# A change to a kernel

A Trainium2 kernel in raw Bass. Each change is traced through the code before it is run; then its result is given, and at the end why.

## The inputs

From the reference program:

~~~python
D_MODEL = 2048
BATCH = 1
SEQ = 256
DEPTH = 1
CHUNK = 64
D_MIX = D_MODEL
D_A = D_MIX // 2
D_B = D_MIX // 4
D_C = D_MIX - D_A - D_B
CONV_A = 3
GMLP_BLOCK = 128
HEADS_B = 4
HEAD_DIM_B = D_B // HEADS_B
CONV_C = 31
D_IN = 3 * D_A + 2 * D_B + 2 * D_C
N_EXPERTS = 32
N_GROUPS = 8
EXPERTS_PER_GROUP = N_EXPERTS // N_GROUPS
TOP_K = 2
D_EXPERT = D_MODEL // 4
MOE_BLOCK = 256
LN_EPS = 1e-5
DEEPNORM_ALPHA = (2 * DEPTH) ** 0.25
DEEPNORM_BETA = (8 * DEPTH) ** -0.25
kernel_name = "hybrid_conv_gmlp_conformer_grouped_moe_deepnorm"
_drawn_inputs = setup_inputs
def setup_inputs(seed: int = 0) -> dict:
    key = jax.random.key(seed)
    ks = jax.random.split(key, 24)
    L, D, E, F = DEPTH, D_MODEL, N_EXPERTS, D_EXPERT
    nrm = lambda k, shape, scale: jax.random.normal(k, shape, jnp.float32) * scale
    return {
        "x": nrm(ks[0], (BATCH, SEQ, D), 1.0),
        "ln_in_g": 1.0 + nrm(ks[1], (D,), 0.02),
        "ln_in_b": nrm(ks[2], (D,), 0.02),
        "w_in": nrm(ks[3], (L, D, D_IN), D ** -0.5),
        "conv_a": nrm(ks[4], (L, CONV_A, D_A), CONV_A ** -0.5),
        "gate_ws": nrm(ks[5], (L, HEADS_B, GMLP_BLOCK, GMLP_BLOCK), GMLP_BLOCK ** -0.5),
        "gate_bs": 1.0 + nrm(ks[6], (L, HEADS_B, GMLP_BLOCK), 0.1),
        "ln_v_g": 1.0 + nrm(ks[7], (L, D_B), 0.02),
        "ln_v_b": nrm(ks[8], (L, D_B), 0.02),
        "conv_c": nrm(ks[9], (L, CONV_C, D_C), CONV_C ** -0.5),
        "conv_c_b": nrm(ks[10], (L, D_C), 0.02),
        "ln_c_g": 1.0 + nrm(ks[11], (L, D_C), 0.02),
        "ln_c_b": nrm(ks[12], (L, D_C), 0.02),
        "w_out": nrm(ks[13], (L, D_MIX, D), DEEPNORM_BETA * D_MIX ** -0.5),
        "ln1_g": 1.0 + nrm(ks[14], (L, D), 0.02),
        "ln1_b": nrm(ks[15], (L, D), 0.02),
        "w_router": nrm(ks[16], (D, E), D ** -0.5),
        "b_router": nrm(ks[17], (E,), 0.01),
        "w1": nrm(ks[18], (L, E, D, F), D ** -0.5),
        "w3": nrm(ks[19], (L, E, D, F), D ** -0.5),
        "w2": nrm(ks[20], (L, E, F, D), DEEPNORM_BETA * F ** -0.5),
        "ln2_g": 1.0 + nrm(ks[21], (L, D), 0.02),
        "ln2_b": nrm(ks[22], (L, D), 0.02),
    }
def setup_inputs(seed=0):
    import zlib
    import numpy as np
    out = dict(_drawn_inputs(seed))
    spreads = {}
    factors = {'ln_v_g': 8.0,
     'ln_v_b': 14.447,
     'conv_c_b': 3.38,
     'ln_c_g': 13.762,
     'ln_c_b': 8.0,
     'ln2_g': 7.641,
     'ln2_b': 7.818}
    for name, (base, spread) in spreads.items():
        noise = np.random.default_rng([zlib.crc32(name.encode()), seed]).standard_normal(out[name].shape)
        drawn = base * np.exp(spread * noise) if base else spread * noise
        out[name] = __import__('jax').numpy.asarray(drawn.astype(out[name].dtype))
    for name, factor in factors.items():
        out[name] = (out[name] * factor).astype(out[name].dtype)
    return out
~~~

## The kernel

This version passes the check below. Parts that the changes do not touch are left out, as marked.

~~~python
from contextlib import ExitStack
import concourse.bass as bass
from concourse import mybir
P = 128
F32 = mybir.dt.float32
F32R = mybir.dt.float32r
I32 = mybir.dt.int32
ALU = mybir.AluOpType
ACT = mybir.ActivationFunctionType
AX_X = mybir.AxisListType.X
EPS = 1e-5
ALPHA = 2.0 ** 0.25
FAR = 1e30
def hybrid_layer(nc, x, ln_in_g, ln_in_b, w_in, conv_a, gate_ws, gate_bs, ln_v_g, ln_v_b,
                 conv_c, conv_c_b, ln_c_g, ln_c_b, w_out, ln1_g, ln1_b, w_router, b_router,
                 w1, w3, w2, ln2_g, ln2_b, out):
    _, SEQ, D = x.shape
    TT = SEQ // P
    KT = D // P
    TAPS_A, D_A = conv_a.shape[1:]
    TAPS_C, D_C = conv_c.shape[1:]
# ... lines 22 to 27 left out
    CW = 512
    CT = CW // P
    NG, GE = 8, 4
    CAP = 64
    BLOCKS = SEQ // CAP
# ... lines 33 to 40 left out
    HALF = KT // 2
    SPLIT_FILLS = 32
    COMBINED = (4, 2)
# ... lines 44 to 47 left out
    PAD_A, PAD_C = TAPS_A - 1, TAPS_C - 1
    assert TT == 2 and BLK == P and D_A == 2 * CW and D_B == D_C == CW and HEADS == CT
    assert TWO * STEP_UNITS % SLOTS == 0 and PAIRS % TWO == 0
    UNIT = 4
    UNITS = KT // UNIT
    U_LEN = UNIT * CW
    UNIT_FLOATS = 2 * U_LEN
    assert UNIT_FLOATS == HALF * CW == TT * D
    N_UNITS = N_MIX * UNITS
    SPLITS = 3
    PRODUCTS = ((0, 0), (0, 1), (1, 0))
    GROUPS = KT // 4
# ... lines 60 to 66 left out
    assert len(in_cols) == N_IN
    with ExitStack() as ctx:
        def sb(name, shape, dt=F32):
            return ctx.enter_context(nc.sbuf_tensor(name, shape, dt))
        def sem(name):
            return ctx.enter_context(nc.semaphore(name))
        def aligned():
            return (nc.sbuf_base + 31) // 32 * 32
        ring_at = aligned()
# ... lines 76 to 79 left out
        c_at = aligned()
        area_c = sb("area_c", [P, KT, SEQ])
        d_at = aligned()
        area_d = sb("area_d", [P, KT, SEQ])
        area_g = sb("area_g", [P, 2, D])
        psum = ctx.enter_context(nc.psum_tensor("psum", [P, 8, CW], F32))
        raw_bytes = 4 * 2 * UNIT_FLOATS
        w_high = [nc.alloc_sbuf_tensor_at(f"w_high{b}", [P, UNIT, CW], F32R, offset=ring_at + raw_bytes + 4 * U_LEN * b)
                  for b in range(SPLITS)]
        w_low = [nc.alloc_sbuf_tensor_at(f"w_low{q}", [P, UNIT, CW], F32R, offset=ring_at + 4 * U_LEN * q)
                 for q in range(UNITS)]
# ... lines 91 to 96 stand in the diff
        flat_a = area_a[:].rearrange("p t d -> p (t d)")
        flat_g = area_g[:].rearrange("p t d -> p (t d)")
        def quarter(flat, n):
            return flat[:, n * CT * SEQ:(n + 1) * CT * SEQ]
        plain = quarter(flat_a, 0).rearrange("p (c s) -> p c s", c=CT)
        sigm = quarter(flat_a, 1).rearrange("p (c s) -> p c s", c=CT)
        work = quarter(flat_a, 2).rearrange("p (c s) -> p c s", c=CT)
        v_rows = quarter(flat_a, 3).rearrange("p (k c) -> p k c", k=2)
        u_cm = quarter(flat_g, 0).rearrange("p (c s) -> p c s", c=CT)
        v_tm = quarter(flat_g, 1).rearrange("p (t c) -> p t c", t=TT)
        yc = quarter(flat_g, 2).rearrange("p (c s) -> p c s", c=CT)
# ... lines 108 to 110 left out
        for parts, width in ((CT, PAD_C + SEQ), (CT, PAD_A + SEQ), (1, CW), (CT, ROWS), (HEADS, BLK), (HEADS, BLK),
# ... lines 112 to 114 left out
        assert at <= UNIT_FLOATS
        glu, gated_x, rows_all, chan, ws_raw, ws_t, ln_all = smalls
        tile_sums = glu
        ln_rows = ln_all[0:2 * KT, 0, :]
        rows = rows_all[0:ROWS, 0, :]
        ln_chan = sb("ln_chan", [P, 4, KT])
        gain = sb("gain", [P, 2, KT])
# ... lines 122 to 124 left out
        before = sb("before", [P, P])
# ... lines 126 to 134 left out
        c_rstd = sb("c_rstd", [P, 2, SEQ])
# ... lines 136 to 141 left out
        flat_d = area_d[:].rearrange("p k s -> p (k s)")
        y_sb = flat_d[:, 0:NC * CW].rearrange("p (b d) -> p b d", b=NC)
        y_high, y_low = (nc.alloc_sbuf_tensor_at(f"y_{name}", [P, 2, CW], F32R, offset=d_at + 4 * 2 * CW * i)
                         for i, name in enumerate(("high", "low")))
# ... lines 146 to 149 left out
        router_w = sb("router_w", [P, 2 * KT * E])
        w_rt, w_scaled = (router_w[:, n * KT * E:(n + 1) * KT * E].rearrange("p (k e) -> p k e", k=KT)
# ... lines 152 to 158 left out
        gathered = area_c[:].rearrange("p k s -> p (k s)")[:, 0:KT * P].rearrange("p (k s) -> p k s", k=KT)
        hidden_t_2 = area_c[:].rearrange("p k s -> p (k s)")[:, KT * P:KT * P + CW].rearrange("p (f s) -> p f s", f=FT)
        one_hot_t_2 = nc.alloc_sbuf_tensor_at("one_hot_t_2", [P, TT, P], F32R, offset=c_at + 4 * (KT * P + CW))
# ... lines 162 to 177 left out
        in_high, in_low = sem("in_high_ready"), sem("in_low_ready")
        consts = sem("consts_ready")
        units_done = sem("units_done")
        experts_done = sem("expert_units_done")
        drained = [sem(f"psum_drained{i}") for i in range(3)]
        extra_ready, extra_drained = sem("extra_ready"), sem("extra_drained")
        dve_step = sem("dve_step")
        var_ready, root_ready = sem("var_ready"), sem("root_ready")
        scale_ready, normed, stats_done = sem("norm_scale_ready"), sem("normed"), sem("stats_done")
        h0_ready, vn_ready, conv_c_step = sem("h0_ready"), sem("vn_ready"), sem("conv_c_step")
        z_ready, z_used, y_b_done = sem("z_ready"), sem("z_used"), sem("y_b_done")
# ... lines 189 to 194 stand in the diff
        tile0_done, part_ready, part_kept = sem("first_tile_products_done"), sem("logit_part_ready"), sem("logit_part_kept")
        normed_late = sem("second_half_normed")
        w_sums_ready, rows_summed, rows_kept = sem("w_sums_ready"), sem("rows_summed"), sem("rows_kept")
        r_turned, r_kept, logits_fixed = sem("sums_turned"), sem("sums_kept"), sem("logits_fixed")
        logits_ready, probs_ready, picks_ready, ranks_ready = (
            sem(n) for n in ("logits_ready", "probs_ready", "picks_ready", "ranks_ready"))
        flag_ready = sem("flag_ready")
# ... lines 202 to 212 left out
        def slot_of(m):
            assert m not in HELD
# ... lines 215 to 218 left out
            return 16 * sum(2 if i < SPLIT_FILLS else 1
                            for i in range(m + 1) if i not in HELD and slot_of(i) == slot_of(m))
        SPREAD_BANK = 6
        def quarter_of(m, r):
            if m == HELD[1]:
                return flat_a[:, r * D:(r + 1) * D]
            if m == HELD[0]:
# ... lines 226 to 233 stand in the diff
            return row.partition_broadcast(P)
        def group_of(g, t):
            half, r = divmod(g, 2)
            rows_of = area_a[:, t, half * D // 2:(half + 1) * D // 2].rearrange("p (s k) -> p k s", s=P)
            return (area_b[:, t, g * CW:(g + 1) * CW].rearrange("p (k s) -> p k s", k=UNIT),
                    rows_of[:, r * UNIT:(r + 1) * UNIT])
        block = ctx.enter_context(nc.Block())
        @block.sync
        def _(sp):
            for t in range(TT):
                sp.dma_start(area_a[:, t, :], x[0, t * P:(t + 1) * P, :]).then_inc(s_x[t], 16)
                if t == 0:
                    for r, src in enumerate((ln_in_g, ln_in_b)):
                        sp.dma_start(ln_rows[r * KT:(r + 1) * KT, :],
# ... lines 248 to 269 left out
            def load_quarter(m, r):
                sp.dma_start(quarter_of(m, r), half_matrix(m % STEP_UNITS, m // STEP_UNITS)[:, r * D:(r + 1) * D]).then_inc(
                    held_loaded[HELD.index(m)] if m in HELD else loaded[slot_of(m)], 16)
            ahead = {UNITS * N_IN + 4 + i: at for i, at in enumerate(((2, 0), (2, 1), (7, 1), (0, 0), (0, 1), (1, 0), (1, 1)))}
            for u in range(N_UNITS):
# ... lines 275 to 279 left out
                if u >= UNITS:
                    sp.wait_ge(units_done, u - UNITS + 1)
                sp.dma_start(raw_unit(u), src.rearrange("(q k p) c -> q p k c", q=UNITS, p=P)[q]).then_inc(
                    raw_loaded[q], 16)
                if u == UNITS * (N_IN + 2) - 1:
                    load_norm_rows()
                    sp.wait_ge(y_b_done, 1)
                    sp.wait_ge(yc_done, CT)
                    sp.wait_ge(drained[0], 4)
                if u in ahead:
                    load_quarter(*ahead[u])
                if u == UNITS - 1:
# ... lines 292 to 295 left out
                    for r, src in enumerate((ln1_g[0], ln1_b[0])):
                        sp.dma_start(ln_rows[r * KT:(r + 1) * KT, :], src.rearrange("(k p) -> k p", p=P)).then_inc(s_ln, 16)
# ... lines 298 to 308 left out
            for freed, quarters in ((UNITS - 3, ((3, 0),)), (UNITS - 2, ((3, 1), (6, 0), (6, 1))),
                                    (UNITS - 1, ((4, 0), (5, 0))), (UNITS, ((4, 1), (5, 1), (7, 0), (HELD[0], 0), (HELD[0], 1)))):
                sp.wait_ge(units_done, N_UNITS - UNITS + freed)
# ... lines 312 to 379 left out
            for t in range(TT):
                for h in range(2):
                    sp.wait_ge(y_out, 2 * t + h + 1)
                    cols = slice(h * D // 2, (h + 1) * D // 2)
# ... lines 384 to 386 left out
        def _(pool):
# ... lines 388 to 399 left out
            nc.gpsimd.memset(gated_x[:, :, 0:PAD_A], 0.0).then_inc(consts, 1)
            pool.wait_ge(consts, 8)
            nc.gpsimd.memset(ws_t[P // 2:P, :, 0:BLK // 2], 0.0).then_inc(consts, 1)
            def input_low(k):
                pool.wait_ge(in_high, TT * k + 1)
                tiles = slice(4 * k, 4 * k + 4)
                nc.gpsimd.tensor_tensor(in_part[1][:, tiles, 0:P], area_d[:, tiles, 0:P],
                                        in_part[0][:, tiles, 0:P].bitcast(F32), ALU.subtract).then_inc(in_low_pool, 1)
# ... lines 408 to 411 left out
            nc.gpsimd.tensor_scalar(rows_1, rows_1, ALPHA, None, ALU.mult).then_inc(rows_scaled, 1)
        CONSTS = 9
        @block.tensor
        def _(pe):
            pe.wait_ge(consts, CONSTS)
            def turn_rows(ready, t):
                for g in range(KT // 4):
# ... lines 419 to 426 left out
            pe.transpose(psum[:, 7, 0:2 * KT], ln_rows, ident[0:2 * KT, 0:2 * KT]).then_inc(ln_turned, 1)
            def keep_clock(n, bank):
                for _ in range(n):
                    pe.matmul(psum[:, bank, 0:2 * TT * CAP], ones[:], slot_no[:].rearrange("p t s -> p (t s)"),
                              start=True, stop=True)
            keep_clock(5, 4)
            turn_rows(normed, 0)
            pe.wait_ge(ln_chan_ready, 1)
            turn_rows(normed, 1)
            pe.wait_ge(h_cm_ready[0], 1)
            keep_clock(4, 0)
            def unit(u):
# ... lines 439 to 448 stand in the diff
                    if n == 0:
                        pe.wait_ge(in_high, TT * (q + 1))
                        pe.wait_ge(in_low_pool, q + 1)
                        pe.wait_ge(in_low, q + 1)
                    for k in range(UNIT):
                        kk = UNIT * q + k
                        for c in range(CT):
                            for a, b in PRODUCTS:
                                mm = pe.matmul(o[:, c, :], w[a][:, k, c * P:(c + 1) * P], in_part[b][:, kk, :],
                                               start=kk == 0 and a + b == 0 and c % 2 == 0,
                                               stop=kk == KT - 1 and a == 1, skip_group_check=True)
                    mm.then_inc(units_done, 1)
                    if q in after:
                        after[q]()
            def tokens(n, after=()):
                after = dict(after)
                if n >= 3:
                    pe.wait_ge(drained[n % 3], n // 3)
                o = chunk_psum(n)
                for q in range(UNITS):
                    w = unit(UNITS * n + q)
                    if n == N_IN:
                        pe.wait_ge(in_high, TT * KT // 4 + (1 if q == 0 else UNITS))
                        pe.wait_ge(in_low, GROUPS + (1 if q == 0 else UNITS))
                    by_tile = n >= N_IN and q == UNITS - 1
                    order = [(k, t) for k in range(UNIT) for t in range(TT)]
                    if by_tile:
                        order.sort(key=lambda at: at[1])
                    for k, t in order:
                        kk = UNIT * q + k
                        for a, b in PRODUCTS:
                            mm = pe.matmul(o[:, t, :], in_part[a][:, kk, t * P:(t + 1) * P], w[b][:, k, :],
                                           start=kk == 0 and a + b == 0, stop=kk == KT - 1 and a == 1)
                        if by_tile and (k, t) == (UNIT - 1, 0):
                            mm.then_inc(tile0_done, 1)
                    mm.then_inc(units_done, 1)
                    for job, c in after.get(q, ()):
# ... lines 486 to 488 left out
            for c in range(CT):
# ... lines 490 to 492 left out
            pe.transpose(psum[:, 6, CT * ROWS:CT * ROWS + 2 * KT], ln_rows,
                         ident[0:2 * KT, 0:2 * KT]).then_inc(extra_ready, 1)
            pe.wait_ge(s_ws, 16)
            for h in range(HEADS):
                mm = pe.transpose(psum[:, 7, h * P:(h + 1) * P], ws_raw[:, h, :], ident[:])
            mm.then_inc(extra_ready, 1)
            channels(1)
            tokens(2)
# ... lines 501 to 507 stand in the diff
                                   start=True, stop=True)
            mm.then_inc(z_ready, 1)
            channels(5)
# ... lines 511 to 517 stand in the diff
                pe.wait_ge(c_sq, 1)
                pe.matmul(psum[:, 7, 0:SEQ], mean_w[:], tile_sums[:, 2, 0:SEQ], start=True, stop=True).then_inc(c_var, 1)
            channels(8, {0: mean_c, 2: variance_c})
            channels(9)
            pe.wait_ge(w_sums_ready, 1)
            pe.matmul(psum[:, 6, 0:2 * E], ones[:], w_sums.rearrange("p r e -> p (r e)"),
                      start=True, stop=True).then_inc(rows_summed, 1)
            def turn_sums(c):
# ... lines 526 to 531 left out
                for t in range(TT):
                    if t == 0:
                        pe.wait_ge(first_sums, c + 1)
                    else:
                        if c == NC - 1:
                            fold_part()
                        pe.wait_ge(drained[n % 3], n // 3 + 1)
                    for j in range(CT):
# ... lines 540 to 542 left out
            def logits_part(c):
                if c == 0:
                    pe.wait_ge(drained[2], 4)
                pe.wait_ge(r_kept, TT * (c + 1))
                for j in range(CT):
                    mm = pe.matmul(psum[j * E:(j + 1) * E, 4, 0:SEQ], w_scaled[:, CT * c + j, :],
                                   area_d[:, CT * c + j, :], start=c == 0, stop=c == NC - 2, skip_group_check=True)
                if c == NC - 2:
                    mm.then_inc(part_ready, 1)
            def fold_part():
                pe.wait_ge(part_kept, 1)
                for t in range(TT):
                    pe.matmul(psum[:, 5, t * E:(t + 1) * E], logit_part[:, t * P:(t + 1) * P], fold[:],
                              start=t == 0, stop=False, skip_group_check=True)
            def logits_rest():
                for t in range(TT):
                    pe.wait_ge(r_kept, TT * (NC - 1) + t + 1)
                    for k in range(KT - CT, KT):
                        mm = pe.matmul(psum[:, 5, t * E:(t + 1) * E], area_d[:, k, t * P:(t + 1) * P],
                                       w_scaled[:, k, :], start=False, stop=k == KT - 1, skip_group_check=True)
# ... lines 563 to 582 left out
            pe.matmul(psum[:, 1, 0:2 * E], before[:], picks, start=True, stop=False, skip_group_check=True)
            pe.matmul(psum[:, 1, 2 * E:3 * E], ones[:], picks[:, 0:E], start=False, stop=False, skip_group_check=True)
            pe.matmul(psum[:, 1, E:3 * E], ones[:], picks, start=False, stop=True,
                      skip_group_check=True).then_inc(ranks_ready, 1)
# ... lines 587 to 593 left out
            def arrived(m):
                pair = (m // 2 * 2, m // 2 * 2 + 1)
                if m % 2 == 0:
                    for n in pair:
                        if n in HELD:
                            pe.wait_ge(held_loaded[HELD.index(n)], 16 * 2)
                        else:
                            pe.wait_ge(loaded[slot_of(n)], arrivals(n))
                elif LATE <= m < LATE + 6:
# ... lines 603 to 611 left out
            def combine(it, c):
# ... lines 613 to 617 left out
                for t in range(TT):
                    bank = COMBINED[c % 2] + t
                    pe.matmul(psum[:, bank, :], one_hot_t[:, t, :], y_high[:, c % 2, :], start=True, stop=False)
                    mm = pe.matmul(psum[:, bank, :], one_hot_t[:, t, :], y_low[:, c % 2, :], start=False, stop=True)
                mm.then_inc(comb_ready, 1)
            def combine_apart(it, c):
# ... lines 624 to 628 left out
                for t in range(TT):
                    bank = 2 * (c % 2) + t
                    pe.matmul(psum[:, bank, :], one_hot_t_2[:, t, :], y_high[:, c % 2, :], start=True, stop=False)
                    mm = pe.matmul(psum[:, bank, :], one_hot_t_2[:, t, :], y_low[:, c % 2, :], start=False, stop=True)
# ... lines 633 to 640 left out
            def unit_products(it, s, halves_of, behind, first=False, row=None, units=range(2 * UNITS)):
                for j in units:
# ... lines 643 to 645 left out
                    for k in range(UNIT):
                        kk = UNIT * (j % UNITS) + k
                        for i in range(2):
                            mm = pe.matmul(psum[i * CAP:(i + 1) * CAP, j // UNITS, :],
                                           gathered[:, kk, i * CAP:(i + 1) * CAP], w[i][:, k, :],
# ... lines 651 to 791 left out
        def _(act):
# ... lines 793 to 795 left out
            def normalise_tile(t):
                act.wait_ge(scale_ready, t + 1)
                for h in range(2):
                    cols = slice(h * D // 2, (h + 1) * D // 2)
                    act.activation(area_b[:, t, cols], area_a[:, t, cols], ACT.Identity,
                                   scale=rstd[:, t, 2:3], bias=rstd[:, t, 3:4]).then_inc(normed, 1)
            def normalise_group(g):
                for t in range(TT):
                    dst, src = group_of(g, t)
                    act.activation(dst, src, ACT.Identity,
# ... lines 806 to 808 left out
            def high(u):
                act.wait_ge(raw_loaded[u % UNITS], 16 * (u // UNITS + 1))
                if u >= SPLITS:
                    act.wait_ge(units_done, u - SPLITS + 1)
                act.activation(w_high[u % SPLITS][:], raw_unit(u), ACT.Copy).then_inc(high_ready, 1)
            def input_plain(g):
                t, k = divmod(4 * g, KT)
                act.wait_ge(extra_ready, g + 1)
                for j in range(4):
                    ins = act.activation(area_d[:, k + j, t * P:(t + 1) * P], psum[:, g, j * P:(j + 1) * P],
# ... lines 819 to 821 left out
            def input_high(g):
                t, k = divmod(4 * g, KT)
                e, n = brought[g]
                act.wait_ge(h_cm_ready[e], n + 1)
                at = slice(k, k + 4), slice(t * P, (t + 1) * P)
                act.activation(in_part[0][:, at[0], at[1]], area_d[:, at[0], at[1]], ACT.Copy).then_inc(in_high, 1)
            root(1, slice(0, 1))
            normalise_tile(0)
            act.wait_ge(ln_turned, 1)
            act.activation(ln_chan[:, 0:2], psum[:, 7, 0:2 * KT].rearrange("p (r k) -> p r k", r=2),
                           ACT.Copy).then_inc(ln_chan_ready, 1)
            act.wait_ge(ln_chan_ready, 1)
            root(2, slice(1, 2))
            normalise_tile(1)
            input_high(0)
            high(0)
            input_high(4)
            for q in range(1, GROUPS):
# ... lines 840 to 842 left out
                if q < SPLITS:
                    high(q)
# ... lines 845 to 849 left out
            def keep_small():
                act.wait_ge(extra_ready, TT * KT // 4 + 1)
                act.activation(chan[:], psum[:, 6, 0:CT * ROWS].rearrange("p (c r) -> p c r", c=CT),
                               ACT.Copy).then_inc(extra_drained, 1)
                act.activation(ln_chan[:, 2:4], psum[:, 6, CT * ROWS:CT * ROWS + 2 * KT].rearrange(
                    "p (r k) -> p r k", r=2), ACT.Copy).then_inc(extra_drained, 1)
                act.wait_ge(extra_ready, TT * KT // 4 + 2)
                wsp = psum[:, 7, :].rearrange("p (h i) -> p h i", h=HEADS)
                act.activation(ws_t[0:P // 2], wsp[0:P // 2], ACT.Copy)
                act.activation(ws_t[P // 2:P, :, BLK // 2:], wsp[P // 2:P, :, BLK // 2:],
                               ACT.Copy).then_inc(extra_drained, 1)
            def after_chunk(n):
                act.wait_ge(units_done, UNITS * (n + 1))
                if n == 0:
# ... lines 864 to 876 stand in the diff
                for c in range(CT):
                    act.activation(area_d[:, 12 + c, :], yc[:, c, :], ACT.Silu,
                                   scale=chan[:, c, TAPS_C + 1:TAPS_C + 2],
                                   bias=chan[:, c, TAPS_C + 2:TAPS_C + 3]).then_inc(yc_done, 1)
            def output_high(q):
                act.wait_ge(units_done, UNITS * (N_IN - 1) + q + 1)
                if q == 0:
                    act.wait_ge(drained[0], 3)
                elif q == 1:
                    act.wait_ge(drained[0], 4)
                elif q == 2:
                    act.wait_ge(y_b_done, 1)
                else:
                    act.wait_ge(yc_done, CT)
                rows_q = slice(4 * q, 4 * q + 4)
                act.activation(in_part[0][:, rows_q, :], area_d[:, rows_q, :], ACT.Copy).then_inc(in_high, 1)
            def keep_sums(c):
                for t in range(TT):
                    act.wait_ge(r_turned, TT * c + t + 1)
                    act.activation(area_d[:, CT * c:CT * (c + 1), t * P:(t + 1) * P],
                                   psum[:, 6 + t, :].rearrange("p (j s) -> p j s", j=CT),
                                   ACT.Copy).then_inc(r_kept, 1)
            for u in range(1, N_UNITS):
                if u >= SPLITS:
                    high(u)
# ... lines 902 to 905 left out
                if u == 4 * UNITS:
                    root(3, slice(0, TT))
# ... lines 908 to 917 left out
                if u == UNITS * N_IN + 2:
                    act.wait_ge(rows_summed, 1)
                    act.activation(logit_rows, psum[:, 6, 0:2 * E].rearrange("p (r e) -> p r e", r=2),
                                   ACT.Copy).then_inc(rows_kept, 1)
# ... lines 922 to 930 left out
            act.activation(logit_part, psum[:, 4, 0:SEQ], ACT.Copy).then_inc(part_kept, 1)
            keep_sums(3)
            root(4, slice(0, TT))
# ... lines 934 to 946 left out
            def keep_y_high(it, c, close=False):
# ... lines 948 to 950 left out
                act.activation(y_high[:, c % 2, :], psum[:, 4 + c, :], ACT.Copy).then_inc(y_high_ready, 1)
            def keep_slot_gates(it):
                act.wait_ge(slot_gates_ready, it + 1)
                act.activation(slot_gate[0:CAP], psum[0:CAP, 3, 0:1], ACT.Copy)
                act.activation(slot_gate[CAP:P], psum[CAP:P, 3, 1:2], ACT.Copy).then_inc(slot_gates_kept, 1)
            def keep_turned(it, hidden_to, one_hot_to):
                act.wait_ge(ht_ready, it + 1)
                act.activation(hidden_to, psum[:, 0, :].rearrange("p (f s) -> p f s", f=FT),
                               ACT.Copy).then_inc(ht_drained, 1)
                act.wait_ge(gt_ready, it + 1)
                act.activation(one_hot_to[:], psum[:, 1, 0:TT * P].rearrange("p (t s) -> p t s", t=TT),
                               ACT.Copy).then_inc(gt_drained, 1)
# ... lines 963 to 976 left out
            def last_step():
# ... lines 978 to 984 left out
                for c in range(NC):
                    keep_y_high(it - 1, c)
                    if c == 1:
                        act.wait_ge(gt_ready, PAIRS)
                        act.activation(one_hot_t_2[:], halves(psum[:, 0, 0:TT * P]), ACT.Copy).then_inc(gt_drained, 1)
                act.wait_ge(half_turned, 1)
                act.activation(hidden_t_2[:, 0:FT // 2], halves(psum[:, 0, 0:FT // 2 * P]), ACT.Copy).then_inc(half_kept, 1)
                act.wait_ge(ht_ready, PAIRS)
                act.activation(hidden_t_2[:, FT // 2:FT], halves(psum[:, 1, 0:FT // 2 * P]),
                               ACT.Copy).then_inc(ht_drained, 1)
# ... lines 995 to 1012 left out
            root(5, slice(0, TT))
        @block.vector
        def _(dve):
            v = nc.vector
            steps = [0]
            def link(ins):
                steps[0] += 1
                ins.then_inc(dve_step, 1)
                dve.wait_ge(dve_step, steps[0])
            def variance(t):
                v.tensor_scalar(rstd[:, t, 0], mv[:, t, 1], EPS, None, ALU.add).then_inc(var_ready, 1)
# ... lines 1024 to 1026 left out
            def norm_scale(n, one):
                inverse_root(n, one)
                v.scalar_tensor_tensor(out=rstd[:, one, 3], in0=mv[:, one, 0], scalar=-1.0, in1=rstd[:, one, 2],
                                       op0=ALU.mult, op1=ALU.mult).then_inc(scale_ready, one.stop - one.start)
            def scale_shift(t, h):
                dve.wait_ge(s_g, 32)
                cols = slice(h * D // 2, (h + 1) * D // 2)
                dst = area_b[:, t, cols]
                dve.wait_ge(normed, 2 * t + h + 1)
                link(v.tensor_tensor(dst, dst, area_g[:, 0, cols], ALU.mult))
                v.tensor_tensor(dst, dst, area_g[:, 1, cols], ALU.add).then_inc(h0_ready, 1)
            for t in range(TT):
                dve.wait_ge(s_x[t], 16)
                for c in range(NC):
                    link(v.bn_stats(stats[:, t, c, :], area_a[:, t, c * CW:(c + 1) * CW]))
                    if t == 1 and c == 0:
                        norm_scale(1, slice(0, 1))
                link(v.bn_aggr(mv[:, t, :], stats[:, t]))
                variance(slice(t, t + 1))
            norm_scale(2, slice(1, 2))
            dve.wait_ge(ln_chan_ready, 1)
            def input_low(q):
                tiles = slice(4 * q, 4 * q + 4)
                dve.wait_ge(in_high, TT * (q + 1))
                v.tensor_tensor(in_part[1][:, tiles, P:SEQ], area_d[:, tiles, P:SEQ],
                                in_part[0][:, tiles, P:SEQ].bitcast(F32), ALU.subtract).then_inc(in_low, 1)
            def input_plain(g):
                t, k = divmod(4 * g, KT)
                dve.wait_ge(extra_ready, g + 1)
                for j in range(4):
                    ins = v.tensor_scalar(area_d[:, k + j, t * P:(t + 1) * P],
                                          psum[:, g, j * P:(j + 1) * P], ln_chan[:, 0, k + j:k + j + 1],
                                          ln_chan[:, 1, k + j:k + j + 1], ALU.mult, ALU.add)
                ins.then_inc(h_cm_ready[0], 1)
            def low(u):
                dve.wait_ge(high_ready, u + 1)
                v.tensor_tensor(w_low[u % UNITS][:], raw_unit(u), w_high[u % SPLITS][:].bitcast(F32),
# ... lines 1064 to 1066 left out
            low(0)
# ... lines 1068 to 1070 left out
            low(1)
            input_low(2)
            low(2)
            input_low(3)
            def glu_product():
                dve.wait_ge(drained[0], 1)
                dve.wait_ge(drained[1], 1)
                dve.wait_ge(consts, CONSTS)
                dve.wait_ge(extra_drained, 3)
                dve.wait_ge(h0_ready, 2 * TT)
                link(v.tensor_tensor(glu[:, :, PAD_C:], plain, sigm, ALU.mult))
            def conv_c_taps(first, end):
                for k in range(first, end):
                    for c in range(CT):
                        if k >= 1:
                            dve.wait_ge(conv_c_step, (k - 1) * CT + c + 1)
                        tap = chan[:, c, k:k + 1]
                        src = glu[:, c, k:k + SEQ]
                        if k == 0:
                            ins = v.tensor_scalar(yc[:, c, :], src, tap, chan[:, c, TAPS_C:TAPS_C + 1],
                                                  ALU.mult, ALU.add)
                        else:
                            ins = v.scalar_tensor_tensor(out=yc[:, c, :], in0=src, scalar=tap, in1=yc[:, c, :],
                                                         op0=ALU.mult, op1=ALU.add)
                        ins.then_inc(conv_c_step, 1)
            v_ps = chunk_psum(2)
            def v_statistics():
                dve.wait_ge(units_done, 3 * UNITS)
# ... lines 1099 to 1101 left out
                variance(slice(0, TT))
            def v_normalise():
                inverse_root(3, slice(0, TT))
                link(v.tensor_scalar(v_tm[:, 0, :], v_ps[:, 0, :], mv[:, 0, 0:1], rstd[:, 0, 2:3],
                                     ALU.subtract, ALU.mult))
                v.tensor_scalar(v_tm[:, 1, :], v_ps[:, 1, :], mv[:, 1, 0:1], rstd[:, 1, 2:3],
                                ALU.subtract, ALU.mult).then_inc(drained[2], 1)
                dve.wait_ge(drained[2], 1)
                dve.wait_ge(s_vrow, 16 * 3)
# ... lines 1111 to 1119 stand in the diff
                dve.wait_ge(drained[0], 2)
                v.tensor_tensor(area_d[:, 8:12, :], work, u_cm, ALU.mult).then_inc(y_b_done, 1)
            def add_tiles(src, first, summed):
                pair = tile_sums[:, first:first + 2, 0:SEQ]
                link(v.tensor_tensor(pair, src[:, 0:2, :], src[:, 2:4, :], ALU.add))
                v.tensor_tensor(pair[:, 0, :], pair[:, 0, :], pair[:, 1, :], ALU.add).then_inc(summed, 1)
            def sum_c():
                dve.wait_ge(conv_c_step, TAPS_C * CT)
                add_tiles(yc, 0, c_summed)
            def norm_c_difference():
                dve.wait_ge(c_mean, 1)
                mean = psum[:, 6:7, 0:SEQ].to_broadcast([P, CT, SEQ])
                link(v.tensor_tensor(yc, yc, mean, ALU.subtract))
                link(v.tensor_tensor(sigm, yc, yc, ALU.mult))
                add_tiles(sigm, 2, c_sq)
            def norm_c():
                dve.wait_ge(c_var, 1)
                v.tensor_scalar(c_rstd[:, 0, :], psum[:, 7, 0:SEQ], EPS, None, ALU.add).then_inc(c_varused, 1)
                dve.wait_ge(root_ready, 4)
                link(v.reciprocal(c_rstd[:, 0, :], c_rstd[:, 1, :]))
                v.tensor_tensor(yc, yc, c_rstd[:, 0:1, :].to_broadcast([P, CT, SEQ]), ALU.mult).then_inc(c_norm, 1)
            def router_weights():
                dve.wait_ge(s_rt, 16)
                dve.wait_ge(extra_drained, 2)
                for dst, r in ((w_scaled, 2), (w_rt, 3)):
                    by = ln_chan[:, r, :].unsqueeze(2).to_broadcast([P, KT, E])
                    link(v.tensor_tensor(dst, w_rt, by, ALU.mult))
                link(v.tensor_reduce(w_sums[:, 0, :], w_scaled.rearrange("p k e -> p e k"), AX_X, ALU.add))
                v.tensor_reduce(w_sums[:, 1, :], w_rt.rearrange("p k e -> p e k"), AX_X,
                                ALU.add).then_inc(w_sums_ready, 1)
            def gated_input(a):
# ... lines 1151 to 1157 stand in the diff
                first = CT * TAPS_A * a
                for k in range(begin, end):
                    for c in range(CT):
                        if k >= 1:
                            dve.wait_ge(conv_step, first + (k - 1) * CT + c + 1)
                        tap = chan[:, c, ROW_A + TAPS_A * a + k:ROW_A + TAPS_A * a + k + 1]
                        src = gated_x[:, c, k:k + SEQ]
                        if k == 0:
                            ins = v.tensor_scalar(work[:, c, :], src, tap, None, ALU.mult)
                        else:
                            ins = v.scalar_tensor_tensor(out=work[:, c, :], in0=src, scalar=tap, in1=work[:, c, :],
                                                         op0=ALU.mult, op1=ALU.add)
                        ins.then_inc(conv_step, 1)
            def gate_a(a):
# ... lines 1172 to 1179 stand in the diff
                v.tensor_tensor(in_part[1][:, tiles, :], area_d[:, tiles, :], in_part[0][:, tiles, :].bitcast(F32),
                                ALU.subtract).then_inc(in_low, 1)
            def residual(n):
                cols = slice((n - N_IN) * CW, (n - N_IN + 1) * CW)
                for t in range(TT):
                    if t == 0:
                        dve.wait_ge(tile0_done, n - N_IN + 1)
                    else:
                        dve.wait_ge(units_done, UNITS * (n + 1))
                    v.scalar_tensor_tensor(out=area_a[:, t, cols], in0=area_b[:, t, cols], scalar=ALPHA,
                                           in1=chunk_psum(n)[:, t, :], op0=ALU.mult, op1=ALU.add).then_inc(
                                               first_sums if t == 0 else drained[n % 3], 1)
                    if t == 0:
                        dve.wait_ge(first_sums, n - N_IN + 1)
                    else:
                        dve.wait_ge(drained[n % 3], n // 3 + 1)
# ... lines 1196 to 1198 left out
            link(v.tensor_reduce(fold[:], ident[:].rearrange("p (j e) -> p e j", e=E), AX_X, ALU.add))
            low(3)
            scale_shift(0, 0)
            low(4)
            scale_shift(0, 1)
            low(5)
            scale_shift(1, 0)
            low(6)
            scale_shift(1, 1)
            low(7)
            low(8)
            router_weights()
            low(9)
            low(10)
            glu_product()
            conv_c_taps(0, 1)
            low(11)
            conv_c_taps(1, 3)
            low(12)
            conv_c_taps(3, 5)
            low(13)
            conv_c_taps(5, 7)
            low(14)
            v_statistics()
            low(15)
            conv_c_taps(7, 8)
            low(16)
# ... lines 1226 to 1231 stand in the diff
            for i in range(3):
                low(23 + i)
                conv_c_taps(18 + 2 * i, 20 + 2 * i)
            low(26)
            gated_input(0)
            conv_a_taps(0, 0, 1)
            low(27)
            conv_a_taps(0, 1, 3)
            low(28)
            conv_c_taps(24, 26)
            low(29)
            conv_c_taps(26, 28)
            low(30)
            gate_a(0)
            conv_c_taps(28, 29)
            low(31)
            conv_c_taps(29, TAPS_C)
            low(32)
# ... lines 1250 to 1255 stand in the diff
            low(37)
            norm_c()
            low(38)
            gated_input(1)
            conv_a_taps(1, 0, 1)
            low(39)
            conv_a_taps(1, 1, 3)
            low(40)
            low_output(0, 0)
            low(41)
# ... lines 1266 to 1269 left out
            for n in range(N_IN, N_MIX):
                for u in range(UNITS * n + 2, min(UNITS * n + 6, N_UNITS)):
                    low(u)
                residual(n)
            variance(slice(0, TT))
            norm_scale(5, slice(0, TT))
# ... lines 1276 to 1282 left out
            for t in range(TT):
                link(v.scalar_tensor_tensor(out=logit_bias[:, t * E:(t + 1) * E], in0=logit_rows[:, 0, :],
                                            scalar=rstd[:, t, 3:4], in1=logit_rows[:, 1, :],
                                            op0=ALU.mult, op1=ALU.add))
            dve.wait_ge(logits_ready, 1)
            for t in range(TT):
                ins = v.scalar_tensor_tensor(out=small[:, t * E:(t + 1) * E], in0=psum[:, 5, t * E:(t + 1) * E],
                                             scalar=rstd[:, t, 2:3], in1=logit_bias[:, t * E:(t + 1) * E],
                                             op0=ALU.mult, op1=ALU.add)
# ... lines 1292 to 1296 left out
            link(v.tensor_tensor(t2(sel), t2(probs), b_rt[:].unsqueeze(1).to_broadcast([P, TT, E]), ALU.add))
# ... lines 1298 to 1308 left out
            link(v.tensor_reduce(g4(wins), beats, AX_X, ALU.add))
            link(v.scalar_tensor_tensor(out=small, in0=wins, scalar=GE - 2.5, in1=sel, op0=ALU.is_ge, op1=ALU.mult))
            scores, first, scratch = (rt_2[:, 2 * TT * E + n * NGT:2 * TT * E + (n + 1) * NGT] for n in range(3))
            link(v.tensor_reduce(scores, g4(small), AX_X, ALU.add))
# ... lines 1313 to 1317 left out
            link(v.tensor_tensor(c3, c3, group_key[:], ALU.mult))
            link(v.tensor_reduce(best, c3, AX_X, ALU.max))
            link(v.tensor_tensor(d3, c3, by_tile, ALU.is_equal))
            v.scalar_tensor_tensor(out=g4(picks), in0=g4(wins), scalar=GE - 2.5,
                                   in1=first.unsqueeze(2).to_broadcast([P, NGT, GE]),
                                   op0=ALU.is_ge, op1=ALU.mult).then_inc(picks_ready, 1)
# ... lines 1324 to 1330 left out
            link(v.scalar_tensor_tensor(out=rank[:, :, 0:E], in0=t2(psum[:, 1, 0:TT * E]), scalar=1.0, in1=t2(picks),
                                        op0=ALU.add, op1=ALU.mult))
            place(0, 0)
            for g in range(UNITS // 2, UNITS):
                for t in range(TT):
                    dst, src = group_of(g, t)
                    v.tensor_scalar(dst, src, rstd[:, t, 2:3], rstd[:, t, 3:4], ALU.mult, ALU.add).then_inc(
# ... lines 1338 to 1340 left out
            link(v.tensor_tensor(small, probs, picks, ALU.mult))
            v.tensor_scalar(overflow[:], best[:, 0:1], float(CAP), None, ALU.is_gt).then_inc(flag_ready, 1)
            dve.wait_ge(flag_ready, 1)
            link(v.tensor_reduce(best, t2(small), AX_X, ALU.add))
            link(v.reciprocal(best, best))
            for b in range(BLOCKS + 1):
                ins = v.tensor_tensor(gate[:, :, b * E:(b + 1) * E], t2(small),
                                      best.unsqueeze(2).to_broadcast([P, TT, E]), ALU.mult)
            ins.then_inc(gates_done, 1)
            for b in range(1, BLOCKS + 1):
                link(v.tensor_scalar(rank[:, :, b * E:(b + 1) * E], rank[:, :, 0:E], -1.0 * CAP * b, None, ALU.add))
# ... lines 1352 to 1355 left out
            def hide(it, last=False):
# ... lines 1357 to 1362 left out
                for h in range(2):
                    cols = slice(h * CW // 2, (h + 1) * CW // 2)
                    ins = v.scalar_tensor_tensor(out=hidden[:, cols].rearrange("p (r n) -> p n r", r=2),
# ... lines 1366 to 1368 left out
                                                 op0=ALU.mult, op1=ALU.mult)
# ... lines 1370 to 1376 left out
            def keep_combined(c, at):
                dve.wait_ge(comb_ready, c + 1)
                cols = slice(c * CW, (c + 1) * CW)
                v.tensor_scalar(area_a[:, 0, cols], psum[:, at, :], 1.0, None, ALU.mult)
                v.tensor_scalar(area_a[:, 1, cols], psum[:, at + 1, :], 1.0, None, ALU.mult).then_inc(comb_added, 1)
            def add_combined(it, c, at, done=False, fresh=False):
# ... lines 1383 to 1385 left out
                cols = slice(c * CW, (c + 1) * CW)
                v.tensor_tensor(area_a[:, 0, cols], area_a[:, 0, cols], psum[:, at, :], ALU.add)
                v.tensor_tensor(area_a[:, 1, cols], area_a[:, 1, cols], psum[:, at + 1, :],
                                ALU.add).then_inc(comb_added, 1)
# ... lines 1390 to 1393 left out
            def add_last(c):
                dve.wait_ge(comb_ready, NC * (PAIRS - 1) + c + 1)
                cols = slice(c * CW, (c + 1) * CW)
                for t in range(TT):
                    v.tensor_tensor(area_a[:, t, cols], area_a[:, t, cols], psum[:, 2 * (c % 2) + t, :],
                                    ALU.add).then_inc(comb_added if t == TT - 1 else first_added, 1)
# ... lines 1400 to 1482 left out
            for m in range(2 * TT):
# ... lines 1484 to 1490 left out
                v.scalar_tensor_tensor(out=area_b[:, t, cols], in0=area_b[:, t, cols], scalar=rstd[:, t, 2:3],
                                       in1=ln2_shift[:, cols], op0=ALU.mult, op1=ALU.add).then_inc(y_out, 1)
# ... lines 1493 to 1511 left out
~~~

## The check

Each version is built for the chip and then run in the instruction-level simulator with its race detector on. The run must end, and the outputs must be finite and agree with the reference within bounds. A version can fail by a data race, a semaphore race, a deadlock, NaN or inf, wrong values, a read of memory that it has not written, or a refusal by the build. The simulator fills memory that was never written with NaN and refuses most reads of bytes that still belong to an earlier tile.

## Change 1, to the kernel above

~~~diff
--- before.py
+++ after.py
@@ -91,6 +91,10 @@
         in_part = [nc.alloc_sbuf_tensor_at("in_high", [P, KT, SEQ], F32R, offset=c_at),
                    nc.alloc_sbuf_tensor_at("in_low", [P, KT, SEQ], F32R, offset=ring_at + raw_bytes + 4 * U_LEN * SPLITS)]
         assert raw_bytes + 4 * (U_LEN * SPLITS + KT * SEQ) <= 4 * 5 * UNIT_FLOATS
+        low_at = ring_at + raw_bytes + 4 * U_LEN * SPLITS
+        APART = (c_at - low_at) // (4 * SEQ)
+        assert APART * 4 * SEQ == c_at - low_at
+        in_both = nc.alloc_sbuf_tensor_at("in_both", [P, APART + KT, SEQ], F32R, offset=low_at)
         def raw_unit(u):
             u = u % UNITS
             return ring[:, u // 2, (u % 2) * U_LEN:(u % 2 + 1) * U_LEN].rearrange("p (k c) -> p k c", k=UNIT)
@@ -189,6 +193,7 @@
         c_summed = sem("c_tiles_summed")
         c_mean, c_sq, c_var, c_varused, c_norm, yc_done = (
             sem(n) for n in ("c_mean_ready", "c_squares_ready", "c_var_ready", "c_var_used", "c_normed", "y_c_done"))
+        wide_kept = sem("wide_high_part_kept")
         conv_step = sem("conv_a_step")
         x1_ready, rows_scaled = sem("scaled_x1_ready"), sem("ln1_rows_scaled")
         rows_spread, first_sums, s_rows = sem("ln1_rows_spread"), sem("first_tile_sums"), sem("ln1_rows_loaded")
@@ -226,8 +231,13 @@
                 return (flat_d[:, 0:D], area_c[:].rearrange("p k s -> p (k s)")[:, KT * P:KT * P + D])[r]
             return slots[slot_of(m)][:, r * D:(r + 1) * D]
         def chunk_psum(n):
-            b = 2 * (n % 3)
+            assert n not in WIDE
+            b = 6 if n == 4 else 2 * (n % 3)
             return psum[:, b:b + 2, :]
+        WIDE = {3: 0, 5: 0, 6: 4, 7: 0}
+        def wide_psum(n):
+            banks = psum[:, WIDE[n]:WIDE[n] + CT, :]
+            return banks[:, :, 0:SEQ], banks[:, :, SEQ:2 * SEQ]
         def channel_psum(n):
             return chunk_psum(n).rearrange("p b (c s) -> p (b c) s", s=SEQ)
         def spread(row):
@@ -439,10 +449,36 @@
                 pe.wait_ge(high_ready, u + 1)
                 pe.wait_ge(low_ready, u + 1)
                 return w_high[u % SPLITS], w_low[u % UNITS]
+            def wide_channels(n, after):
+                for q in range(UNITS):
+                    high, low = unit(UNITS * n + q)
+                    for k in range(UNIT):
+                        kk = UNIT * q + k
+                        for c in range(CT):
+                            chan_cols = slice(c * P, (c + 1) * P)
+                            bank = psum[:, WIDE[n] + c, :]
+                            pe.matmul(bank.rearrange("p (r s) -> p r s", r=2), high[:, k, chan_cols],
+                                      in_both[:, kk:kk + APART + 1:APART, :], start=kk == 0, stop=False,
+                                      skip_group_check=True)
+                            mm = pe.matmul(bank[:, 0:SEQ], low[:, k, chan_cols], in_part[0][:, kk, :], start=False,
+                                           stop=kk == KT - 1, skip_group_check=True)
+                    mm.then_inc(units_done, 1)
+                    if q in after:
+                        after[q]()
             def channels(n, after=()):
                 after = dict(after)
-                if n >= 3:
-                    pe.wait_ge(drained[n % 3], n // 3)
+                if n == 3:
+                    pe.wait_ge(drained[0], 1)
+                    pe.wait_ge(drained[1], 1)
+                elif n == 4:
+                    pe.wait_ge(extra_drained, 3)
+                elif n == 6:
+                    pe.wait_ge(z_used, 1)
+                    pe.wait_ge(drained[1], 2)
+                elif n > 4:
+                    pe.wait_ge(drained[(n - 2) % 3], (n - 2) // 3 + 1)
+                if n in WIDE:
+                    return wide_channels(n, after)
                 o = channel_psum(n)
                 for q in range(UNITS):
                     w = unit(UNITS * n + q)
@@ -501,7 +537,7 @@
             channels(3)
             channels(4)
             pe.wait_ge(vn_ready, 1)
-            z = psum[:, 6:8, :].rearrange("p b (h s) -> p (b h) s", s=SEQ)
+            z = psum[:, 4:6, :].rearrange("p b (h s) -> p (b h) s", s=SEQ)
             for h in range(HEADS):
                 for t in range(TT):
                     mm = pe.matmul(z[:, h, t * P:(t + 1) * P], v_tm[:, t, h * P:(h + 1) * P], ws_t[:, h, :],
@@ -511,7 +547,7 @@
             channels(6)
             channels(7)
             def mean_c():
-                pe.wait_ge(z_used, 1)
+                pe.wait_ge(drained[0], 3)
                 pe.wait_ge(c_summed, 1)
                 pe.matmul(psum[:, 6, 0:SEQ], mean_w[:], tile_sums[:, 0, 0:SEQ], start=True, stop=True).then_inc(c_mean, 1)
             def variance_c():
@@ -864,13 +900,13 @@
                     act.activation(plain, channel_psum(n), ACT.Copy).then_inc(drained[0], 1)
                 elif n == 1:
                     act.activation(sigm, channel_psum(n), ACT.Sigmoid).then_inc(drained[1], 1)
-                elif n == 3:
-                    act.activation(u_cm, channel_psum(n), ACT.Copy).then_inc(drained[0], 1)
-                elif n == 4 or n == 7:
-                    if n == 4:
-                        act.wait_ge(conv_c_step, CT)
-                    else:
+                elif n in WIDE:
+                    if n == 7:
                         act.wait_ge(drained[2], 2)
+                    dst = {3: u_cm, 5: gated_x[:, :, PAD_A:], 6: area_d[:, 0:CT, :], 7: plain}[n]
+                    act.activation(dst, wide_psum(n)[0], ACT.Copy).then_inc(wide_kept, 1)
+                elif n == 4:
+                    act.wait_ge(conv_c_step, CT)
                     act.activation(plain, channel_psum(n), ACT.Copy).then_inc(drained[1], 1)
             def silu_c():
                 act.wait_ge(c_norm, 1)
@@ -1111,9 +1147,12 @@
                 link(v.tensor_tensor(v_tm, v_tm, v_rows[:, 0:1, :].to_broadcast([P, TT, CW]), ALU.mult))
                 v.tensor_tensor(v_tm, v_tm, v_rows[:, 1:2, :].to_broadcast([P, TT, CW]),
                                 ALU.add).then_inc(vn_ready, 1)
+            def add_parts(n, dst):
+                dve.wait_ge(wide_kept, list(WIDE).index(n) + 1)
+                return v.tensor_tensor(dst, dst, wide_psum(n)[1], ALU.add)
             def gate_b():
                 dve.wait_ge(z_ready, 1)
-                z = psum[:, 6:8, :].rearrange("p b (h s) -> p (b h) s", s=SEQ)
+                z = psum[:, 4:6, :].rearrange("p b (h s) -> p (b h) s", s=SEQ)
                 link(v.tensor_tensor(work[:, :, 0:P], z[:, :, 0:P], gate_shift, ALU.add))
                 v.tensor_tensor(work[:, :, P:SEQ], z[:, :, P:SEQ], gate_shift, ALU.add).then_inc(z_used, 1)
                 dve.wait_ge(z_used, 1)
@@ -1151,7 +1190,10 @@
                 n = N_FIRST + 3 * a
                 dve.wait_ge(units_done, UNITS * (n + 2))
                 dve.wait_ge(drained[1], 2 + a)
-                v.tensor_tensor(gated_x[:, :, PAD_A:], plain, channel_psum(n + 1), ALU.mult).then_inc(drained[2], 1)
+                if a == 0:
+                    link(add_parts(n + 1, gated_x[:, :, PAD_A:]))
+                v.tensor_tensor(gated_x[:, :, PAD_A:], plain, gated_x[:, :, PAD_A:] if a == 0 else channel_psum(n + 1),
+                                ALU.mult).then_inc(drained[2], 1)
                 dve.wait_ge(drained[2], 2 + a)
                 dve.wait_ge(y_b_done, 1)
             def conv_a_taps(a, begin, end):
@@ -1172,8 +1214,10 @@
                 n = N_FIRST + 3 * a + 2
                 dve.wait_ge(conv_step, CT * TAPS_A * (a + 1))
                 dve.wait_ge(units_done, UNITS * (n + 1))
-                v.tensor_tensor(area_d[:, CT * a:CT * (a + 1), :], work, channel_psum(n),
-                                ALU.mult).then_inc(drained[0], 1)
+                dst = area_d[:, CT * a:CT * (a + 1), :]
+                if a == 0:
+                    link(add_parts(n, dst))
+                v.tensor_tensor(dst, work, dst if a == 0 else channel_psum(n), ALU.mult).then_inc(drained[0], 1)
             def low_output(q, turn):
                 dve.wait_ge(in_high, TT * KT // 4 + turn + 1)
                 tiles = slice(4 * q, 4 * q + 4)
@@ -1226,6 +1270,8 @@
             v_normalise()
             for i in range(5):
                 low(17 + i)
+                if i == 1:
+                    add_parts(3, u_cm).then_inc(drained[0], 1)
                 conv_c_taps(8 + 2 * i, 10 + 2 * i)
             low(22)
             gate_b()
@@ -1250,6 +1296,7 @@
             sum_c()
             low(33)
             low(34)
+            add_parts(7, plain).then_inc(drained[1], 1)
             low(35)
             norm_c_difference()
             low(36)
~~~

### Trace

1. The hunks, in diff order.
   - Hunk 1 adds `low_at`, `APART` and the alias `in_both` over `in_low` through `in_high`.
   - Hunk 2 adds the semaphore `wide_kept`.
   - Hunk 3 puts chunk 4 in banks 6-7 and adds `WIDE` and `wide_psum`.
   - Hunk 4 adds `wide_channels` and new waits in `channels`.
   - Hunk 5 moves `z` to banks 4-5.
   - Hunk 6 makes `mean_c` wait on `drained[0]` 3.
   - Hunk 7 makes ACT copy the first half of chunks 3, 5, 6, 7 and increment `wide_kept`.
   - Hunk 8 adds `add_parts` and moves `z` on the DVE side.
   - Hunks 9 and 10 use `add_parts` in `gated_input(0)` and `gate_a(0)`.
   - Hunks 11 and 12 place `add_parts(3)` after low(18) and `add_parts(7)` after low(34).

2. Does `in_both` index the right bytes? U_LEN is 2048 and raw_bytes is 32768, so `low_at` = ring_at + 32768 + 24576, which is the offset of `in_low`. Row kk of `in_both` is therefore `in_low[kk]`. Row kk + APART starts at low_at + 1024·(kk+APART) = c_at + 1024·kk, which is `in_high[kk]`. The slice `kk:kk + APART + 1:APART` yields exactly these two rows. For kk = 15 its end is APART+16, the tensor size. The divisibility assert depends on left-out allocations; 57344 is 56·1024 and the printed areas are multiples of 1024, so nothing printed trips it.

3. Who writes those bytes? `in_part[0]` is written by ACT and `in_part[1]` by Pool and DVE, all as F32R. Nothing is written under the name `in_both`. PE waited in chunk 0 for `in_high` 2(q+1), `in_low_pool` q+1 and `in_low` q+1 at each q, so all 16 rows are complete before chunk 3. The next writer is `output_high(q)`, which waits for units_done 36+q+1, after all wide chunks. Dim 0 remains the partition; the stride is a free-dimension step inside one row of the alias. If the ring ends at 5 slots and two 16 KiB areas follow, the step is 56·256 = 14336 elements, within 16 bits.

4. Arithmetic: columns 0:256 receive high·x_low, then low·x_high; columns 256:512 receive high·x_high. These are the three `PRODUCTS`. `start=kk == 0` is on a matmul that covers all 512 columns of its own bank. The Trainium skill's PSUM page says `first_mm` clears the whole bank over the written quadrants and overwrites, and later matmuls accumulate. The second matmul at kk=0 adds to columns already set. The 256:512 half never sees `stop`, yet the same page says `last_mm` has no observable effect. Output is 2×256 = 512 fp32, one bank.

5. Banks, chunk by chunk.
   - Chunk 3 takes 0-3 and waits for `drained[0]` 1 and `drained[1]` 1, the reads of chunks 0 and 1.
   - Chunk 4 takes 6-7 and waits for `extra_drained` 3, the last copy of the transposed weights.
   - `z` takes 4-5; `vn_ready` follows `drained[2]` 1, the last read of `v_ps`.
   - Chunk 5 takes 0-3 and waits for `drained[0]` ≥ 2, from `add_parts(3)`, which itself follows ACT's read.
   - Chunk 6 takes 4-7 and waits for `z_used` 1 and `drained[1]` 2, the latter being chunk 4's copy.
   - Chunk 7 takes 0-3 and waits for `drained[2]` ≥ 2. That increment follows the linked `add_parts(5)`.

6. The tail of the rotation. Chunk 8 takes 4-5 and waits for `drained[0]` 3, chunk 6's product. Chunk 9 takes 0-1 and waits for `drained[1]` 3, from `add_parts(7)`. Chunk 10 takes 2-3 with `drained[1]` 3, chunk 11 takes 4-5 with `drained[2]` 3, and chunk 12 takes 0-1 with `drained[0]` 4. Banks 6 and 7 for mean and variance follow chunk 6 through `drained[0]` 3. Every reuse has its reader's count.

7. Can ACT and DVE collide in a wide bank? ACT reads `[0]`, DVE reads `[1]` of the same banks. `dve.wait_ge(wide_kept, list(WIDE).index(n) + 1)` gives 1, 2, 3, 4 for 3, 5, 6, 7, and only ACT increments, in that order. The accesses are ordered.

8. Does ACT overwrite something live in its new destinations? `gated_x[:, :, PAD_A:]` at chunk 5 precedes `conv_a_taps(0, …)`, and the memset pad is disjoint. `area_d[:, 0:CT]` at chunk 6 held the input; its readers produced the parts PE awaited before unit 3, while ACT waits units_done 28. Tiles 8-11 and 12-15 are separate. `plain` at chunk 7 waits `drained[2]` 2, after the product that read it. `u_cm` keeps its old writer's timing.

9. Same-engine visibility on DVE. `add_parts(5)` and `add_parts(6)` are wrapped in `link`. `add_parts(3)` increments `drained[0]` and `gate_b` waits for 2 before reading `u_cm`. `add_parts(7)` increments `drained[1]` and `gated_input(1)` waits for 3. Each add has one PSUM input and a 4×256 shape on all operands.

10. Semaphore mixing: `drained[0]` gets ACT's 1, then DVE's 2, and DVE reached the second only after `wide_kept` 1, issued later on ACT than the first. `drained[1]` gets ACT's 1 and 2, then DVE's 3 after `wide_kept` 4. The order is fixed.

11. Deadlock around `add_parts(3)`: DVE stands after low(18), so PE can finish 19 units. ACT needs units_done 16 for chunk 3, so ACT can reach the copy. At `add_parts(5)` low(26) is done and 24 units are needed. At `gate_a(0)` low(30) is done and 28 are needed. At `add_parts(7)` low(34) is done; 32 are needed, and the `c_summed` that PE awaits after unit 32 precedes it.

12. One suspicion remains: is `after_chunk` called for 5 and 6, which previously had no branch? The loop lines 902-905 are left out. The definition has an unconditional wait and a chain that falls through for other n, which fits a call for every chunk. The printed lines show no exclusion.

13. PE progress: `gate_b` sits after low(22) and waits `z_ready`, issued before chunk 5, and its own `drained[0]` 2. Chunk 6 begins at unit 24, so `z_used` arrives. Chunk 7 begins at unit 28, while `gated_input(0)` precedes low(27). Chunk 8 begins at unit 32, after `gate_a(0)`, which precedes low(31). No cycle forms.

14. Weighing: no printed line gives an unordered access, a missing product or a cycle. The riskiest new access is the strided `in_both` read spanning two tensors. It is closed by the `APART` assert and chunk 0's waits. The left-out call site and the builder's treatment of an alias with no writer of its own leave some doubt. The forecast is that the version passes.

Verdict before the run: it passes the check (chance of passing: 77 in 100).

### Result

The version read memory that it had not written, or went out of bounds.

~~~text
RuntimeError: Attempt to read data for sbuf tensor in_both_58 (id: 22) accessed memory that's potentially conflicting with
  - in_high_56 (line 91, 
~~~

## Trying a fix

The message, cut after line 91, says that a read through `in_both` (58, id 22) met bytes held by `in_high` (56), allocated at line 91. Step 2 shows that rows kk and kk + APART are the bytes of `in_low` and `in_high`. ACT writes the high rows through `in_part[0]`, Pool and DVE the low rows through `in_part[1]`. Nothing writes through `in_both`, yet the first wide matmul of chunk 3 reads it. The `in_both` line set the fault off: `chunk 0` reads each part by its writer's name. No wait changes that ownership. The repair has to give writers and readers one tensor. Making both `in_part` entries views of `in_both` does so at every use, the low rows' same slip included, and keeps the wide matmul.

~~~diff
--- before.py
+++ after.py
@@ -89,6 +89,4 @@
         w_low = [nc.alloc_sbuf_tensor_at(f"w_low{q}", [P, UNIT, CW], F32R, offset=ring_at + 4 * U_LEN * q)
                  for q in range(UNITS)]
-        in_part = [nc.alloc_sbuf_tensor_at("in_high", [P, KT, SEQ], F32R, offset=c_at),
-                   nc.alloc_sbuf_tensor_at("in_low", [P, KT, SEQ], F32R, offset=ring_at + raw_bytes + 4 * U_LEN * SPLITS)]
         assert raw_bytes + 4 * (U_LEN * SPLITS + KT * SEQ) <= 4 * 5 * UNIT_FLOATS
         low_at = ring_at + raw_bytes + 4 * U_LEN * SPLITS
@@ -96,4 +94,5 @@
         assert APART * 4 * SEQ == c_at - low_at
         in_both = nc.alloc_sbuf_tensor_at("in_both", [P, APART + KT, SEQ], F32R, offset=low_at)
+        in_part = [in_both[:, APART:APART + KT, :], in_both[:, 0:KT, :]]
         def raw_unit(u):
             u = u % UNITS
~~~

Every write and read of the two parts now goes through `in_both`, at the same addresses, so the read finds its own bytes. No semaphore count or space total changes. The new risk is that `in_both` also spans the memory between the parts: a check by whole span instead of by accessed bytes would object. The printed `w_low` and `raw_unit` share the ring unit by unit and passed, which speaks for bytes. A fault in the later wide chunks may still be hidden. Chance of passing: 80 in 100.

The patched version passed the check.

The run confirms that accesses through one tensor satisfy the ownership check, and that no later wide chunk held a second refusal; the patched version was not run on a chip. The patch only quiets the check, by giving the same bytes one tensor name. Addresses, instructions and waits stay the same, and it gives up no overlap and no part of the change. The printed lines show no other place to mend.

## Why change 1 failed

The rule comes from the check's own statement, that the simulator refuses most reads of bytes that still belong to an earlier tile. Here the message names `in_high` as the tensor in conflict with the read through `in_both`, although the addresses agree. Before the change, the `PRODUCTS` matmuls read each part through the same `in_part` entry that its writers used, which protected these lines.

That the refused read is the matmul with kk = 0 in chunk 3 is likely, since it is the first to read `in_both`. Chunk 0's waits on `in_high`, `in_low_pool` and `in_low` already put the writes before it, at the addresses that it reads.

On a chip. Only the checker objects to this; by the code and the pages no harm to the result on a chip follows (not run).

The trace in hindsight. The facts in step 3 hold, but it stopped short of the deciding question. It recorded "Nothing is written under the name `in_both`", then turned to the semaphore waits. Ordering answers the race question; it does not answer who owns the bytes.

The stated check "refuses most reads of bytes that still belong to an earlier tile", and the two `alloc_sbuf_tensor_at` calls for `in_high` and `in_low` stood just above the new one. Together with the absence of any write through `in_both`, they pointed to the failure before the run.

Step 14 is where the trace goes wrong. It calls the strided read the riskiest access and says that the `APART` assert and chunk 0's waits close it, and it forecasts a pass. The assert settles only the address arithmetic, and the waits settle only the order. The missing writer was left as some doubt about the builder, although it was the simulator's check that it concerned.

The recount agrees with step 3's stride on its condition about the left-out allocations (a ring of 5 slots followed by two 16 KiB areas): 56 rows, or 14336 elements. The waits in steps 5 and 6 also recount correctly.

To carry over. When a change adds an `alloc_sbuf_tensor_at` alias over live tensors and reads through it, check that the bytes were written through that same tensor. Correct addresses and semaphore order do not satisfy the simulator's ownership check.
